# A change to a kernel

A Trainium2 kernel in raw Bass. Each change is traced through the code before it is run; then its result is given, and at the end why.

## The inputs

From the reference program:

~~~python
D_MODEL = 1024
BATCH = 1
SEQ = 256
DEPTH = 2
DEC_BATCH = 1
DEC_SEQ = 32
PAST_LEN = 256
CHUNK = 64
MIX_W = 256
N_BRANCH = 4
NORM_EPS = 1e-6
A_HEADS = 4
A_HEAD = 64
A_DECAY_LORA = 32
A_AAA_LORA = 32
A_GATE_LORA = 64
A_GN_EPS = 64e-5
A_SIZES = (MIX_W, MIX_W, MIX_W, A_DECAY_LORA, A_AAA_LORA, A_GATE_LORA)
A_PROJ = sum(A_SIZES)
B_HEADS = 4
B_HEAD = 64
B_IDX_HEADS = 4
B_IDX_DIM = 32
B_TOPK = 256
B_QBLOCK = 128
B_SIZES = (B_HEADS * B_HEAD, B_HEAD, B_HEAD, B_IDX_HEADS * B_IDX_DIM, B_IDX_DIM, B_IDX_HEADS)
B_PROJ = sum(B_SIZES)
C_GROUPS = 4
C_GROUP_W = MIX_W // C_GROUPS
C_WINDOWS = (2, 4, 8, 16)
C_STATE = max(C_WINDOWS) - 1
D_HEADS = 4
D_KV_HEADS = 2
D_GROUP = D_HEADS // D_KV_HEADS
D_HEAD = 64
WINDOW = 128
D_SIZES = (D_HEADS * D_HEAD, D_KV_HEADS * D_HEAD, D_KV_HEADS * D_HEAD)
D_PROJ = sum(D_SIZES)
GATE_PROJ = N_BRANCH * D_MODEL
TOP_SIZES = (A_PROJ, B_PROJ, MIX_W, D_PROJ, GATE_PROJ)
P_IN = sum(TOP_SIZES)
REL_BUCKETS = 32
REL_MAX_DIST = 128
~~~

The reference program's inputs, by name, type and shape:

~~~text
x_prompt: float32 [1, 256, 1024]
x_sample: float32 [1, 32, 1024]
state_a_shift: float32 [2, 1, 1, 896]
state_a_wkv: float32 [2, 1, 4, 64, 64]
cache_b_k: float32 [2, 1, 256, 64]
cache_b_v: float32 [2, 1, 256, 64]
cache_b_idx: float32 [2, 1, 256, 32]
state_c_pool: float32 [2, 1, 15, 256]
cache_d_k: float32 [2, 1, 128, 2, 64]
cache_d_v: float32 [2, 1, 128, 2, 64]
norm_mix: float32 [2, 1024]
w_in: float32 [2, 1024, 6308]
a_mu: float32 [2, 896]
a_w0: float32 [2, 256]
a_w2: float32 [2, 32, 256]
a_a0: float32 [2, 256]
a_a2: float32 [2, 32, 256]
a_g2: float32 [2, 64, 256]
a_kk: float32 [2, 4, 64]
a_ka: float32 [2, 4, 64]
a_rk: float32 [2, 4, 64]
a_ln_w: float32 [2, 4, 64]
a_ln_b: float32 [2, 4, 64]
b_qn: float32 [2, 64]
b_kn: float32 [2, 64]
c_w: float32 [2, 4, 64, 64]
c_scale: float32 [2, 256]
d_qn: float32 [2, 64]
d_kn: float32 [2, 64]
d_sink: float32 [2, 4]
rel_bias: float32 [32, 8]
w_branch: float32 [2, 4, 256, 1024]
w_out: float32 [2, 1024, 1024]
norm_ffn: float32 [2, 1024]
f_gate: float32 [1, 1024, 2816]
f_up: float32 [1, 1024, 2816]
f_down: float32 [1, 2816, 1024]
router: float32 [1, 1024, 8]
e_gate: float32 [1, 8, 1024, 3584]
e_up: float32 [1, 8, 1024, 3584]
e_down: float32 [1, 8, 3584, 1024]
~~~

## The kernel

This version passes the check below. Parts that the changes do not touch are left out, as marked.

~~~python
from contextlib import ExitStack
import numpy as np
import concourse.bass as bass
from concourse import mybir
F32 = mybir.dt.float32
I32 = mybir.dt.int32
U32 = mybir.dt.uint32
ALU = mybir.AluOpType
ACT = mybir.ActivationFunctionType
AXX = mybir.AxisListType.X
P = 128
D = 1024
KD = D // P
TP, TS = 256, 32
T = TP + TS
# ... lines 16 to 20 left out
BLK = [(0, 128), (128, 128), (256, 32)]
# ... lines 22 to 24 left out
C0 = FF0 // P
C1 = FF1 // P
RING = 4
MIX = 22
SEL_P, SEL_S = 64, 72
EPS = 1e-6
# ... lines 31 to 39 left out
ARENA = 7168
# ... lines 41 to 69 left out
def build(nc, a, o):
    with ExitStack() as ctx:
# ... lines 72 to 82 left out
        ps = ctx.enter_context(nc.psum_tensor("ps", [P, 8, 512], F32))
        rel_row_dram = nc.dram_tensor("rel_row", [8, RELW], F32, kind="Internal")
        ring = sb("ring", RING * 3072)
        x_ = sb("x", KD * T)
        h_ = sb("h", KD * T)
        m_ = sb("m", KD * T)
# ... lines 89 to 109 left out
        rt_ = sb("t288", T)
# ... lines 111 to 120 left out
        t1_ = sb("t1", 2 * T)
# ... lines 122 to 124 left out
        arena = sb("arena", ARENA)
# ... lines 126 to 128 left out
        x, h, m, gate_a = (v3(t, KD, T) for t in (x_, h_, m_, ga_))
# ... lines 130 to 137 left out
        t288 = rt_[:, :]
        sig2 = v3(lw_, 2, T)
        log_w, rate, gate_g, kk, bonus, t1, bt, kt = (v3(t, 2, T) for t in (lw_, aa_, gg_, kk_, bonus_, t1_, bt_, kt_))
# ... lines 141 to 144 left out
        def c_(name, n=None, rows=P, off=0):
            a0 = CC[name] + off
            return const[0:rows, a0:a0 + n]
        def pv_(name, i=0, r0=0, r1=P):
            return pvec[r0:r1, PV[name] + i:PV[name] + i + 1]
        ident = c_("ident", 128)
        def cut(sizes):
# ... lines 152 to 156 left out
            return lambda name: arena[:, out[name][0]:out[name][0] + out[name][1]]
        rw = cut((("BM", 1024), ("KM", 1024), ("LM", 512), ("Pm", 512), ("AV", 512), ("TBK", 512), ("TV", 256),
                  ("Vm", 512), ("GH", 512), ("GM", 1024), ("QT", 256), ("AT", 512)))
        at_ = cut((("lg", 1152), ("bm", 1152), ("PT", 1024), ("work", 288), ("kdup", T), ("kirep", T), ("vB", 192),
# ... lines 161 to 181 left out
        work = at_("work")
# ... lines 183 to 206 left out
        def ring_full_at(n):
            return s[f"ring_full_{n % RING}"], 16 * (n // RING + 1)
        block = ctx.enter_context(nc.Block())
        @block.sync
        def _(sp):
            def load(n, src):
                sp.dma_start(slot[:, n % RING], src).then_inc(s[f"ring_full_{n % RING}"], 16)
            sp.dma_start(x_[:, :], a["xT"]).then_inc(s["x_in"], 16)
            sp.dma_start(const[:, :], a["const"]).then_inc(s["const_in"], 16)
            for l in range(L):
                for j in range(MIX):
                    n = 44 * l + j
                    if j >= RING:
                        sp.wait_ge(s["mix_free"], MIX * l + j - RING + 1)
                    elif l:
                        sp.wait_ge(s["down_full"], KD * (C0 - RING + j + 1))
                    load(n, a["w_mix"][n if l == 0 else MIX + j])
                if l == 0:
                    for c in range(C0):
                        if c == RING:
                            with sp.Fori(0, 4) as q:
                                for i in range(RING):
                                    sp.wait_ge(s["down_full"], KD * (RING * q + i + 1))
                                    load(MIX + i, a["w_ffn"][RING * (q + 1) + i])
                        if RING <= c < 5 * RING:
                            continue
                        if c < RING:
                            sp.wait_ge(s["mix_free"], MIX - RING + c + 1)
                        else:
                            sp.wait_ge(s["down_full"], KD * (c - RING + 1))
                        load(MIX + c, a["w_ffn"][c])
            with sp.Fori(0, NE * C1 // RING) as q:
                for i in range(RING):
                    sp.wait_ge(s["chunk_free"], RING * q + i + 1)
                    load(66 + i, a["w_exp"][RING * q + i])
            sp.wait_ge(s["npass_made"], 1)
            passes = sp.value_load(npass[0:1, 0:1], min_val=1, max_val=3)
            with sp.If(passes > 1):
                with sp.Fori(1, passes) as p:
                    with sp.Fori(0, NE * C1 // RING) as q:
                        for i in range(RING):
                            sp.wait_ge(s["chunk_free"], p * (NE * C1) + RING * q + i + 1)
                            load(66 + i, a["w_exp"][RING * q + i])
        @block.gpsimd
        def _(pool):
# ... lines 252 to 255 left out
            pool.dma_start(work[0:32, 0:8], a["rel_bias"]).then_inc(s["rel_in"], 16)
            pool.dma_start(arena[0:32, 1152:1152 + RELW], a["bucket"]).then_inc(s["rel_in"], 16)
            for l in range(L):
                if l:
                    pool.wait_ge(s["ffn0_done"], 1)
                for dst, name in ((pvec[:, :], "pvec"), (sink[:, :], "sink"), (shift[:, :], "shift"),
# ... lines 262 to 264 left out
                    pool.dma_start(dst, a[name][l]).then_inc(s["layer_in"], 16)
                pool.dma_start(zc[:, :, CP0 + TP:CS0], a["pool_state"][l]).then_inc(s["layer_in"], 16)
                if l == 0:
                    pool.wait_ge(s["rel_row_made"], 1)
                    pool.dma_start(rel_row_dram.ap(), arena[0:8, 0:RELW]).then_inc(s["rel_row_out"], 16)
# ... lines 270 to 275 left out
                pool.wait_ge(s["in_made"], 18 * (l + 1))
# ... lines 277 to 289 left out
            pool.dma_start(o["yT"], x_[:, :]).then_inc(s["out_done"], 16)
# ... lines 291 to 293 left out
        def _(pe):
# ... lines 295 to 297 left out
            def sheet(l, key):
                return slot[:, (44 * l + SHEET_AT[key] // 3) % RING, SHEET_AT[key] % 3, :]
            def take(l, key):
                if SHEET_AT[key] % 3 == 0:
                    pe.wait_ge(*ring_full_at(44 * l + SHEET_AT[key] // 3))
            def free_upto(first, l, k):
                to_mix = MIX - RING if l == L - 1 else MIX
                done = min(k // 3, to_mix) if freed[0] < to_mix else k // 3
                if done > freed[0]:
# ... lines 307 to 336 stand in the diff
            def lora_products():
                pe.wait_ge(s["lora_made"], n("lora_made"))
                pe.wait_ge(s["layer_in"], n("layer_in", 16 * 12))
                for j in range(2):
                    cj = slice(128 * j, 128 * j + 128)
                    mm(ps[:, 2 + j, 0:T], lora[0:32, cj], t1[0:32, 0], start=True, stop=True)
                    mm(ps[:, 4 + j, 0:T], lora[32:64, cj], zs[32:64, 6], start=True, stop=True)
                    i = mm(ps[:, 6 + j, 0:T], lora[64:128, cj], t1[64:128, 0], start=True, stop=True)
                i.then_inc(s["lora_full"], 1)
            def head_sums(src, bank, made, signal):
                if made:
                    pe.wait_ge(s[made], n(made))
                for j in range(2):
                    i = mm(ps[:, bank + j, 0:T], c_("sum64", 128), src[:, j], start=True, stop=True)
                i.then_inc(s[signal], 1)
            def qk_norm():
                pe.wait_ge(s["qk_sq"], n("qk_sq"))
                for t in range(6):
                    i = mm(ps[:, 2 + t, 0:T], c_("sum64", 128), rstd[:, t], start=True, stop=True)
# ... lines 356 to 361 left out
            def attn_prep():
                pe.wait_ge(s["qk_made"], n("qk_made"))
                pe.wait_ge(s["y_2_made"], n("y_2_made"))
                mm(ps[:, 2, 0:T], c_("twice", 128, 64), zq[0:64, 2], start=True, stop=True)
                mm(ps[:, 3, 0:T], c_("four", 128, 32), zk[0:32], start=True, stop=True)
                for b, (t0, nt) in enumerate(BLK):
                    for q, src in enumerate((zq[:, 2], zv, zk)):
                        i = nc.tensor.transpose(ps[0:nt, 4 + q, 128 * b:128 * b + 128], src[:, t0:t0 + nt], ident)
                i.then_inc(s["prep_full"], 1)
                pe.wait_ge(s["prep_made"], n("prep_made", 2))
            def flip_table():
                pe.wait_ge(s["table_in"], 16 * 8)
                for hh in range(8):
                    if hh >= 4:
                        pe.wait_ge(s["flip_made"], hh - 3)
                    mm(ps[:, 2 + hh % 4, :], c_("flip", 128), T_rel[:, hh, :], start=True, stop=True) \
                        .then_inc(s["flip_full"], 1)
                pe.wait_ge(s["flip_made"], 8)
            def index_scores(b):
                t0, nt = BLK[b]
                nk = (128, 256, 288)[b]
                for hh in range(4):
                    r = slice(32 * hh, 32 * hh + 32)
                    q = zi[r, t0:t0 + nt]
                    if b < 2:
                        i = mm(ps[0:nt, 2 + hh, 0:nk], q, kirep[r, 0:nk], start=True, stop=True)
                    else:
                        mm(ps[0:nt, 2 + hh, 0:256], q, kic[r, :], start=True, stop=True)
                        i = mm(ps[0:nt, 2 + hh, 256:288], q, kirep[r, t0:t0 + nt], start=True, stop=True)
                i.then_inc(s["idx_full"], 1)
                pe.wait_ge(s["idx_read"], n("idx_read"))
            def logits(kind, b):
                t0, nt = BLK[b]
                nk = (128, 256)[b] if b < 2 else 0
                for hh in range(4):
                    j, par = hh // 2, hh % 2
                    r = slice(64 * par, 64 * par + 64)
                    q = zq[r, j + (0 if kind == "B" else 3), t0:t0 + nt]
# ... lines 400 to 403 left out
                    else:
                        w = 256 if kind == "B" else 128
                        mm(ps[0:nt, 2 + hh, 0:w], q, kc, start=True, stop=True)
                        i = mm(ps[0:nt, 2 + hh, w:w + 32], q, k[:, t0:t0 + nt], start=True, stop=True)
                i.then_inc(s["lg_full"], 1)
            def weighted(kind, b):
                t0, nt = BLK[b]
# ... lines 411 to 415 left out
                for kb, (k0, nk) in enumerate(kbs):
                    for hh in range(4):
                        bank = 6 + kb if b < 2 else 6
                        c0 = 128 * hh if b < 2 else 128 * kb + 32 * hh
                        i = nc.tensor.transpose(ps[0:nk, bank, c0:c0 + nt], lg[0:nt, hh, k0:k0 + nk], ident[0:nt, 0:nt])
# ... lines 421 to 433 left out
            def merge(l, br, d0, d1):
                for d in range(d0, d1):
                    k0 = 32 * l + KD * (2, 3, 1, 0).index(br) + d
                    key = ("branch", br, d // 4)
                    if d % 4 == 0:
                        take(l, key)
                    bank = 1
# ... lines 441 to 446 left out
                    else:
                        bank = d % 2
                        pe.wait_ge(s["merged"], k0 - (d > 0))
                    w = sheet(l, key).rearrange("p (d k c) -> p d k c", d=4, k=2)
                    for k in range(2):
                        i = mm(ps[:, bank, 0:T], w[:, d % 4, k, :], y[br][:, k], start=(k == 0), stop=(k == 1))
                    i.then_inc(s["br_full"], 1)
            def out_tiles(l):
                pe.wait_ge(s["merged"], 32 * (l + 1))
                for d in range(KD):
                    if d >= 2:
                        pe.wait_ge(s["out_added"], KD * l + d - 1)
                    col_tile(l, ("out", d), d % 2, "out_full")
            def rwkv_block(b):
                t0, nt = BLK[b]
                tk = slice(t0, t0 + nt)
# ... lines 463 to 465 left out
                for bank, lhs in ((2, bt), (4, kt)):
                    for hh in range(4):
                        j, r = hh // 2, slice(64 * (hh % 2), 64 * (hh % 2) + 64)
                        i = mm(ps[0:nt, bank + hh % 2, 2 * nt * j:2 * nt * j + 2 * nt].rearrange("p (c t) -> p c t", c=2),
# ... lines 470 to 476 left out
                for bank, (s0, s1) in ((2, (AR[:, :, 0], zs[:, 4:6])), (3, (bt, kt))):
                    for q, src in enumerate((s0, s1)):
                        for j in range(2):
                            i = nc.tensor.transpose(ps[0:nt, bank, 256 * q + 128 * j:256 * q + 128 * j + 128],
                                                    src[:, j, tk], ident)
# ... lines 482 to 552 left out
                        i = mm(ps[:, 6, nt * j + cs * c:nt * j + cs * c + cs], SS[:, si, j, :], QT[:, j, cs * c:cs * c + cs],
                               start=False, stop=(c == nch - 1))
                i.then_inc(s["O_full"], 1)
# ... lines 556 to 573 stand in the diff
                    for d in range(KD):
                        if not (static and 8 * c + d < 4):
# ... lines 576 to 582 stand in the diff
                with pe.Fori(0, 4) as q:
                    for i in range(RING):
                        gu(i, 16 * q + ring_full_at(MIX + RING + i)[1])
                        down(4 * q + 3 + i, (3 + i) % 4, False)
                for c in (19, 20):
# ... lines 588 to 596 stand in the diff
                        i = mm(ps[0:nt, 0, 8 * b:8 * b + 8], h[:, k, t0:t0 + nt], router[:, k, :],
                               start=(k == 0), stop=(k == KD - 1))
                i.then_inc(s["rt_full"], 1)
                for b, (t0, nt) in enumerate(BLK):
                    for half in range(2):
                        if 2 * b + half >= 2:
                            pe.wait_ge(s["htm_made"], 2 * b + half - 1)
                        for k in range(4):
                            i = nc.tensor.transpose(ps[0:nt, 1 + half, 128 * k:128 * k + 128],
                                                    h[:, 4 * half + k, t0:t0 + nt], ident)
# ... lines 607 to 609 left out
                for b, (t0, nt) in enumerate(BLK):
                    for b2 in range(b + 1):
                        n2 = BLK[b2][1]
                        i = mm(ps[0:nt, 0, 8 * b:8 * b + 8], c_("before" if b2 == b else "ones", nt, n2), rmem[0:n2, b2],
                               start=(b2 == 0), stop=(b2 == b))
                for b2 in range(3):
                    n2 = BLK[b2][1]
                    i = mm(ps[:, 0, 32:40], c_("ones", 128, n2), rmem[0:n2, b2], start=(b2 == 0), stop=(b2 == 2))
# ... lines 618 to 620 left out
                def gather(it):
                    pe.wait_ge(s["route_made"], it + 1)
                    for half in range(2):
                        for k in range(4):
                            for b, (t0, nt) in enumerate(BLK):
# ... lines 626 to 637 left out
                def expert(it, before, first, last):
                    g0 = pe.snap(it * C1)
                    def gu(r, c, i):
                        sem, landed = ring_full_at(66 + c)
                        pe.wait_ge(sem, 16 * (it * (C1 // RING) + r) + landed)
                        ffn_gu(66 + i, [ps[:, i % 2, 0:CAP], ps[:, i % 2, CAP:2 * CAP]], hg, "egu_full")
# ... lines 644 to 651 left out
                    gu(0, 0, 0)
                    gu(0, 1, 1)
# ... lines 654 to 656 left out
                    for b, (t0, nt) in enumerate(BLK):
                        i = nc.tensor.transpose(ps[0:CAP, 6, t0:t0 + nt], Gw[0:nt, b, :], ident[0:nt, 0:nt])
                    i.then_inc(s["sel_full"], 1)
                    for c in (1, 2):
                        gu(0, c + 1, c + 1)
                        down(0, c, c)
                    with pe.Fori(0, C1 // RING - 1) as r:
                        for i in range(RING):
                            gu(r, RING + i, i)
# ... lines 666 to 670 left out
                with pe.Fori(0, passes) as p:
# ... lines 672 to 674 left out
                    with pe.Fori(1, NE - 1) as e:
                        before = pe.snap(p * NE + e - 1)
                        expert(pe.snap(before + 1), before, False, False)
                    it7 = pe.snap(p * NE + NE - 1)
                    expert(it7, pe.snap(p * NE + NE - 2), False, True)
                    scatter(it7)
            pe.wait_ge(s["rel_in"], 32)
            mm(ps[0:8, 1, 0:512], work[0:32, 0:8], arena[0:32, 1152:1664], start=True, stop=True)
            mm(ps[0:8, 2, 0:128], work[0:32, 0:8], arena[0:32, 1664:1792], start=True, stop=True).then_inc(s["rel_full"], 1)
            pe.wait_ge(s["const_in"], 16)
            pe.wait_ge(s["state_zero"], 1)
            pe.wait_ge(s["rel_row_made"], 1)
# ... lines 687 to 704 stand in the diff
                for kind, br in (("D", 2), ("B", 3)):
                    for b in range(3):
                        if kind == "B":
# ... lines 708 to 714 left out
                    rwkv_block(b)
                head_sums(oT, 2, None, "mu_full")
                head_sums(t1, 4, "oc_sq", "var_full")
# ... lines 718 to 724 stand in the diff
                if l == 0:
                    dense()
                else:
                    experts()
        @block.scalar
# ... lines 730 to 738 stand in the diff
                dest = [za[:, t] for t in range(7)] + [zq[:, 0], zq[:, 1], zq[:, 2], zi, zk, None, None, zq[:, 3],
                                                      zq[:, 4], zq[:, 5], zv]
                for t in range(18):
                    act.wait_ge(s["in_full"], n("in_full"))
                    if dest[t] is not None:
                        fn(dest[t], ps[:, t % 2, 0:T], ACT.Copy).then_inc(s["in_made"], 1)
# ... lines 745 to 756 stand in the diff
                    fn(log_w[:, j], ps[:, 2 + j, 0:T], ACT.Sigmoid, bias=pv_("a_w0", j))
                    fn(rate[:, j], ps[:, 4 + j, 0:T], ACT.Sigmoid, bias=pv_("a_a0", j))
                fn(gate_g, ps[:, 6:8, 0:T], ACT.Copy).then_inc(s["lora_read"], 1)
                act.wait_ge(s["kk_raw"], n("kk_raw"))
                fn(t1, kk, ACT.Square).then_inc(s["kk_sq"], 1)
            def gates_a(d0, d1):
                for d in range(d0, d1):
                    act.wait_ge(s["ga_full"], n("ga_full"))
                    fn(gate_a[:, d], ps[:, d % 2, 0:T], ACT.Sigmoid).then_inc(s["ga_made"], 1)
            def kk_root():
                act.wait_ge(s["kk_ms"], n("kk_ms"))
                fn(bonus, bonus, ACT.Sqrt).then_inc(s["kk_rt"], 1)
            def decays():
                act.wait_ge(s["logs_made"], n("logs_made"))
                fn(W, logsum, ACT.Exp)
                fn(Winv, logsum, ACT.Exp, scale=-1.0)
                fn(log_w, log_w, ACT.Exp).then_inc(s["w_made"], 1)
# ... lines 774 to 782 left out
            def index_relu(b):
                t0, nt = BLK[b]
# ... lines 785 to 788 left out
            def exps(kind, b):
                t0, nt = BLK[b]
# ... lines 791 to 798 left out
            def turn_out(kind, b):
                t0, nt = BLK[b]
# ... lines 801 to 810 left out
                fn(y[1 if kind == "B" else 3][:, :, t0:t0 + nt], ps[:, 2, 0:2 * nt].rearrange("p (j t) -> p j t", j=2),
# ... lines 812 to 819 left out
            def rwkv_block(b):
                t0, nt = BLK[b]
# ... lines 822 to 826 left out
                for c in range(nch):
                    if nch == 2:
                        fn(Vm[0:nt, c], ps[0:nt, 2, 256:512], ACT.Copy, scale=c_("half", 1, nt, c))
# ... lines 830 to 845 left out
                fn(oT[:, :, t0:t0 + nt], ps[:, 6, 0:2 * nt].rearrange("p (j t) -> p j t", j=2), ACT.Copy) \
                    .then_inc(s["O_up"], 1)
            def head_norm():
                act.wait_ge(s["oc_made"], n("oc_made"))
                fn(t1, oT, ACT.Square).then_inc(s["oc_sq"], 1)
                act.wait_ge(s["var_eps"], n("var_eps"))
                fn(kk, kk, ACT.Sqrt).then_inc(s["gn_rt"], 1)
            def dense():
                with act.Fori(0, C0 // 2) as q:
                    for i in range(2):
                        act.wait_ge(s["gu_full"], 2 * q + i + 1)
                        fn(sg[:, i], ps[:, 2 * i, 0:T], ACT.Silu).then_inc(s["sg_made"], 1)
            def experts():
                for b, (t0, nt) in enumerate(BLK):
# ... lines 860 to 892 left out
                with act.Fori(0, passes) as p:
                    it0 = act.snap(p * NE)
                    gathered(it0)
                    expert(it0, True, False)
                    with act.Fori(1, NE - 1) as e:
                        expert(act.snap(p * NE + e), False, False)
                    expert(act.snap(p * NE + NE - 1), False, True)
                    result(act.snap(p * NE + NE))
# ... lines 901 to 917 stand in the diff
                        act.wait_ge(s["flip_full"], hh + 1)
                        fn(T_rel[:, hh, :], ps[:, 2 + hh % 4, :], ACT.Copy).then_inc(s["flip_made"], 1)
                for kind, br in (("D", 2), ("B", 3)):
# ... lines 921 to 924 left out
                        sigmoids(l, br, (0, 3, 6)[b], (3, 6, 8)[b])
                        turn_out(kind, b)
                for b in range(3):
# ... lines 928 to 934 stand in the diff
            n = Seen()
            v = nc.vector
            steps = [0]
            def then(ins):
                steps[0] += 1
                ins.then_inc(s["dve_step"], 1)
                dve.wait_ge(s["dve_step"], steps[0])
            def norm(gain, ffn):
                dve.wait_ge(s["ms_full"], n("ms_full"))
                v.tensor_scalar(t288, ps[:, 0, 0:T], EPS, None, ALU.add).then_inc(s["ms_eps"], 1)
# ... lines 945 to 952 stand in the diff
                    dve.wait_ge(s["shift_out"], 16)
                for k, t in enumerate((TP - 1, T - 1)):
                    i = v.tensor_copy(ends[:, 7 * k:7 * k + 7], za[:, :, t])
# ... lines 956 to 959 left out
                for k in range(7):
                    i = v.scalar_tensor_tensor(zs[:, k], zs[:, k], pv_("a_mu", k), za[:, k], ALU.mult, ALU.add)
                i.then_inc(s["zs_made"], 1)
                dve.wait_ge(s["zs_made"], l + 1)
                for j in range(2):
                    i = v.tensor_scalar(kk[:, j], zs[:, 2 + j], pv_("a_kk", j), None, ALU.mult)
                i.then_inc(s["kk_raw"], 1)
            def rwkv_vectors(l):
                dve.wait_ge(s["lora_read"], n("lora_read"))
                then(v.tensor_scalar(log_w, log_w, -INV_SQRT_E, None, ALU.mult))
                for j in range(2):
                    i = v.tensor_tensor_scan(logsum[:, j], c_("reset", T), log_w[:, j], 0.0, ALU.mult, ALU.add)
                then(i)
                v.tensor_tensor(log_w, logsum, log_w, ALU.subtract).then_inc(s["logs_made"], 1)
                for j in range(2):
                    i = v.tensor_scalar(bt[:, j], rate[:, j], -1.0, pv_("a_ka", j), ALU.add, ALU.mult)
                then(i)
                then(v.scalar_tensor_tensor(zs[:, 2:4], bt, 1.0, zs[:, 2:4], ALU.add, ALU.mult))
                dve.wait_ge(s["kk_full"], n("kk_full"))
                v.tensor_scalar(bonus, ps[:, 2:4, 0:T], 1e-24, None, ALU.max).then_inc(s["kk_ms"], 1)
                for j in range(2):
                    i = v.scalar_tensor_tensor(t1[:, j], zs[:, j], pv_("a_rk", j), zs[:, 2 + j], ALU.mult, ALU.mult)
                i.then_inc(s["rk_made"], 1)
                dve.wait_ge(s["kk_rt"], n("kk_rt"))
                then(v.reciprocal(bonus, bonus))
                then(v.tensor_tensor(kk, kk, bonus, ALU.mult))
                dve.wait_ge(s["w_made"], n("w_made"))
                v.tensor_tensor(AR[:, :, 1], zs[:, 0:2], W, ALU.mult)
                v.scalar_tensor_tensor(AR[:, :, 0], kk, -1.0, log_w, ALU.mult, ALU.mult)
                then(v.tensor_tensor(bt, kk, rate, ALU.mult))
                v.tensor_tensor(bt, bt, Winv, ALU.mult)
                v.tensor_tensor(kt, zs[:, 2:4], Winv, ALU.mult)
                dve.wait_ge(s["rk_full"], n("rk_full"))
                v.tensor_tensor(bonus, ps[:, 4:6, 0:T], zs[:, 4:6], ALU.mult).then_inc(s["rwkv_in"], 1)
            def qk_norm():
                dve.wait_ge(s["qk_full"], n("qk_full"))
                v.tensor_scalar(rstd, ps[:, 2:8, 0:T], 1.0 / HD, EPS, ALU.mult, ALU.add).then_inc(s["qk_read"], 1)
                dve.wait_ge(s["qk_rt"], n("qk_rt"))
                then(v.reciprocal(rstd, rstd))
                for t, gain in enumerate(("b_qn", "b_qn", "b_kn", "d_qn", "d_qn", "d_kn")):
                    r1 = 64 if t == 2 else P
                    i = v.scalar_tensor_tensor(zq[0:r1, t], zq[0:r1, t], pv_(gain, 0, 0, r1), rstd[0:r1, t], ALU.mult,
# ... lines 1002 to 1007 stand in the diff
                lo, hi = slice(0, 64), slice(64, 128)
                then(v.tensor_tensor(pa[:, :, 1:ZC], zc[:, :, 1:ZC], zc[:, :, 0:ZC - 1], ALU.add))
                then(v.tensor_tensor(pb[:, :, 3:ZC], pa[:, :, 3:ZC], pa[:, :, 1:ZC - 2], ALU.add))
                then(v.tensor_tensor(pa[:, 1, 7:ZC], pb[:, 1, 7:ZC], pb[:, 1, 3:ZC - 4], ALU.add))
                then(v.tensor_tensor(pb[hi, 1, 15:ZC], pa[hi, 1, 15:ZC], pa[hi, 1, 7:ZC - 8], ALU.add))
                for r, buf in ((lo, pa), (hi, pb)):
                    first = buf[r, :, CST:CST + 16]
                    i = v.tensor_tensor(first, first, const[r, CC["cnt"]:CC["cnt"] + 32].rearrange("p (j t) -> p j t", j=2),
                                        ALU.mult)
                then(i)
                for r, buf in ((lo, pa), (hi, pb)):
                    for j in range(2):
# ... lines 1020 to 1025 stand in the diff
                    i = v.tensor_scalar(y[2][:, j, TP:T], ps[:, 2 + j, CS0 - CST:ZC - CST], pv_("c_scale", j), None, ALU.mult)
                i.then_inc(s["y_2_made"], 1)
            def prep():
# ... lines 1029 to 1035 left out
            def choose(b):
                t0, nt = BLK[b]
                nk = (128, 256, 288)[b]
                w = work[0:nt, 0:nk]
                dve.wait_ge(s["idx_read"], n("idx_read"))
                w0 = wi[0:nt, b, 0:1]
                if b < 2:
                    then(v.scalar_tensor_tensor(w, lg[0:nt, 0, 0:nk], w0, c_("adm", nk, nt, 128 * b), ALU.mult, ALU.add))
                else:
                    then(v.tensor_scalar(w, lg[0:nt, 0, 0:nk], w0, None, ALU.mult))
                for hh in range(1, 4):
                    then(v.scalar_tensor_tensor(w, lg[0:nt, hh, 0:nk], wi[0:nt, b, hh:hh + 1], w, ALU.mult, ALU.add))
# ... lines 1048 to 1051 left out
            def scores(kind, b):
                t0, nt = BLK[b]
# ... lines 1054 to 1056 left out
                if kind == "B":
                    mask = work[0:nt, 0:nk].unsqueeze(1).to_broadcast([nt, 4, nk])
                elif b < 2:
                    mask = c_("win", nk, nt, 128 * b).unsqueeze(1).to_broadcast([nt, 4, nk])
                else:
                    mask = None
                if mask is not None:
                    then(v.tensor_tensor(bm[0:nt, :, 0:nk], rel, mask, ALU.add))
# ... lines 1065 to 1067 left out
                then(v.scalar_tensor_tensor(z, ps[0:nt, 2:6, 0:nk], 0.125, rel, ALU.mult, ALU.add))
                then(v.tensor_reduce(mx[0:nt], z, AXX, ALU.max))
                if kind == "D":
                    then(v.tensor_tensor(mx[0:nt], mx[0:nt], sink[0:nt, :], ALU.max))
                    then(v.tensor_scalar(nm[0:nt], mx[0:nt], -1.0, None, ALU.mult))
                    v.tensor_tensor(es[0:nt], sink[0:nt, :], nm[0:nt], ALU.add).then_inc(s["lg_made"], 1)
                else:
                    v.tensor_scalar(nm[0:nt], mx[0:nt], -1.0, None, ALU.mult).then_inc(s["lg_made"], 1)
            def probs(kind, b):
                t0, nt = BLK[b]
                nk = (128, 256, 288 if kind == "B" else 160)[b]
                dve.wait_ge(s["exp_made"], n("exp_made"))
                if kind == "D":
                    then(v.tensor_tensor(sm[0:nt], sm[0:nt], es[0:nt], ALU.add))
# ... lines 1082 to 1084 left out
            def merge(l, br, d0, d1):
                for d in range(d0, d1):
                    k = KD * (2, 3, 1, 0).index(br) + d
                    dve.wait_ge(s["br_full"], n("br_full"))
                    if br == 0:
                        g, bank = gate_a[:, d], d % 2
                    else:
                        dve.wait_ge(s["sig_made"], n("sig_made"))
                        g, bank = sig2[:, k % 2], 1
                    if br == 2:
                        v.tensor_tensor(m[:, d], g, ps[:, bank, 0:T], ALU.mult).then_inc(s["merged"], 1)
                    else:
                        then(v.tensor_tensor(g, g, ps[:, bank, 0:T], ALU.mult))
                        v.tensor_tensor(m[:, d], m[:, d], g, ALU.add).then_inc(s["merged"], 1)
            def rwkv_block(b):
                t0, nt = BLK[b]
# ... lines 1101 to 1105 left out
                for bank, dst, signal in ((2, BM, "BM_made"), (4, KM, "dve_step")):
                    dve.wait_ge(s["wBK_full"], n("wBK_full"))
                    for par in range(2):
                        i = v.tensor_tensor(dst[0:nt, par::2, :, 0:nt],
                                            ps[0:nt, bank + par, 0:4 * nt].rearrange("p (j c t) -> p j c t", j=2, c=2),
                                            upper4, ALU.mult)
                    if signal == "BM_made":
# ... lines 1113 to 1117 left out
                for par in range(2):
                    v.tensor_tensor(LM[0:nt, par::2, 0:nt], ps[0:nt, 6 + par, 0:2 * nt].rearrange("p (j t) -> p j t", j=2),
                                    c_("lower", nt, nt).unsqueeze(1).to_broadcast([nt, 2, nt]), ALU.mult)
                v.tensor_tensor(Pm[0:nt, :, 0:nt], BM[0:nt, :, 0, 0:nt],
                                ident[0:nt, 0:nt].unsqueeze(1).to_broadcast([nt, 4, nt]), ALU.add).then_inc(s["P_up"], 1)
                n("P_up")
                for lv in range(1, levels + 1):
# ... lines 1125 to 1128 left out
                    v.tensor_tensor(Pm[0:nt, :, 0:nt], Pm[0:nt, :, 0:nt],
                                    ps[0:nt, 6, 0:4 * nt].rearrange("p (h t) -> p h t", h=4), ALU.add) \
# ... lines 1131 to 1140 left out
                v.tensor_tensor(AT[:, 0:nch].rearrange("p c j k -> p (c j) k"),
                                ps[:, 4, 0:256 * nch].rearrange("p (c k) -> p c k", c=2 * nch),
                                ident.unsqueeze(1).to_broadcast([P, 2 * nch, P]), ALU.add).then_inc(s["AT_up"], 1)
# ... lines 1144 to 1151 left out
            def head_norm():
                dve.wait_ge(s["mu_full"], n("mu_full"))
                v.scalar_tensor_tensor(oT, ps[:, 2:4, 0:T], -1.0 / HD, oT, ALU.mult, ALU.add).then_inc(s["oc_made"], 1)
                dve.wait_ge(s["var_full"], n("var_full"))
                v.tensor_scalar(kk, ps[:, 4:6, 0:T], 1.0 / HD, GN_EPS, ALU.mult, ALU.add).then_inc(s["var_eps"], 1)
# ... lines 1157 to 1164 left out
            def add_out():
                for d in range(KD):
                    dve.wait_ge(s["out_full"], n("out_full"))
                    v.tensor_tensor(x[:, d], x[:, d], ps[:, d % 2, 0:T], ALU.add).then_inc(s["out_added"], 1)
            def dense():
# ... lines 1170 to 1172 left out
                def add(c, first):
                    for d in range(KD):
                        dve.wait_ge(s["down_full"], KD * c + d + 1)
                        if not first:
                            dve.wait_ge(s["ffn_added"], KD * c + d - KD + 1)
                        v.tensor_tensor(x[:, d], x[:, d], ps[:, 4 + d % 4, 0:T], ALU.add).then_inc(s["ffn_added"], 1)
# ... lines 1179 to 1186 left out
                dve.wait_ge(s["ffn_added"], KD * C0)
            def routing():
# ... lines 1189 to 1205 left out
                for b, nt in rows:
                    i = v.tensor_scalar(rtmp[0:nt, 4 + b:5 + b], rtmp[0:nt, b:b + 1], 1.0, None, ALU.add)
# ... lines 1208 to 1214 left out
                for b, nt in rows:
                    io = c_("iota", NE, nt)
# ... lines 1217 to 1222 left out
                for b, nt in rows:
                    v.scalar_tensor_tensor(rwt[0:nt, b], rl[0:nt, b], rtmp[0:nt, 12 + b:13 + b], rwt[0:nt, b], ALU.mult,
                                           ALU.add)
                    i = v.tensor_tensor(rmem[0:nt, b], rmem[0:nt, b], rl[0:nt, b], ALU.add)
                i.then_inc(s["member_made"], 1)
                dve.wait_ge(s["rank_full"], 1)
                for b, nt in rows:
                    i = v.scalar_tensor_tensor(rpos[0:nt, b], r3[0:nt, b], 1.0, rmem[0:nt, b], ALU.add, ALU.mult)
                then(i)
                for b, nt in rows:
                    v.tensor_scalar(rpos[0:nt, b], rpos[0:nt, b], -1.0, None, ALU.add)
                then(v.tensor_reduce(rtmp[:, 0:1], ps[:, 0, 32:40], AXX, ALU.max))
                then(v.tensor_scalar(rtmp[:, 1:2], rtmp[:, 0:1], float(CAP), 1.0, ALU.is_gt, ALU.add))
                then(v.scalar_tensor_tensor(rtmp[:, 2:3], rtmp[:, 0:1], 2.0 * CAP, rtmp[:, 1:2], ALU.is_gt, ALU.add))
                v.tensor_copy(npass[:, :], rtmp[:, 2:3]).then_inc(s["npass_made"], 1)
            def experts():
# ... lines 1239 to 1241 left out
                def route(e):
                    for b, (t0, nt) in enumerate(BLK):
                        io = c_("iota", CAP, nt)
# ... lines 1245 to 1255 left out
                def add_result(before):
                    for d in range(KD):
                        dve.wait_ge(s["sc_full"], KD * before + d + 1)
                        v.tensor_tensor(x[:, d], x[:, d], ps[:, 2 + d % 2, 0:T], ALU.add).then_inc(s["moe_added"], 1)
# ... lines 1260 to 1280 left out
                with dve.Fori(0, passes) as p:
# ... lines 1282 to 1290 left out
                    result(dve.snap(p * NE + NE))
                    add_result(it7)
                    for b, (t0, nt) in enumerate(BLK):
                        i = v.tensor_scalar(rpos[0:nt, b], rpos[0:nt, b], -float(CAP), None, ALU.add)
                    i.then_inc(s["pass_done"], 1)
                    dve.wait_ge(s["pass_done"], p + 1)
            dve.wait_ge(s["rel_full"], 1)
            then(v.tensor_copy(arena[0:8, 0:512], ps[0:8, 1, 0:512]))
            v.tensor_copy(arena[0:8, 512:640], ps[0:8, 2, 0:128]).then_inc(s["rel_row_made"], 1)
            dve.wait_ge(s["const_in"], 16)
            dve.wait_ge(s["x_in"], 16)
            for l in range(L):
                dve.wait_ge(s["layer_in"], 16 * 12 * (l + 1))
                norm("norm_mix", False)
                if l:
# ... lines 1306 to 1313 stand in the diff
                for kind, br in (("D", 2), ("B", 3)):
                    for b in range(3):
                        if kind == "B":
# ... lines 1317 to 1320 left out
                for b in range(3):
                    merge(l, 1, (0, 3, 6)[b], (3, 6, 8)[b])
                    rwkv_block(b)
                head_norm()
                merge(l, 0, 0, 8)
                add_out()
                norm("norm_ffn", True)
                if l == 0:
                    dense()
                    v.tensor_copy(t288, t288).then_inc(s["ffn0_done"], 1)
                else:
                    experts()
            v.tensor_copy(t288, t288).then_inc(s["y_done"], 1)
def constants():
# ... lines 1335 to 1341 left out
    put("mean_d", np.full((P, P), 1.0 / D))
# ... lines 1343 to 1376 left out
def kernel(**inputs):
# ... lines 1378 to 1393 left out
    mix = np.zeros((L, 3 * MIX, P, 1024), np.float32)
    for l in range(L):
# ... lines 1396 to 1406 left out
        for n, key in enumerate(SHEETS):
            if key[0] == "in":
                mix[l, n] = cols(tiles[key[1]])[0]
            elif key[0] == "gate":
                c0 = 2212 + D * key[1] + P * key[2]
                mix[l, n] = cols(w[:, c0:c0 + P])[0]
            elif key[0] == "branch":
                wb = f["w_branch"][l, key[1]]
                if key[1] == 3:
                    wb = wb[dperm]
                wb = wb[:, 512 * key[2]:512 * key[2] + 512]
                mix[l, n] = wb.reshape(2, P, 4, P).transpose(1, 2, 0, 3).reshape(P, 1024)
            else:
                mix[l, n] = cols(f["w_out"][l][:, P * key[1]:P * key[1] + P])[0]
    A["w_mix"] = mix.reshape(L * MIX, 3, P, 1024).transpose(0, 2, 1, 3)
# ... lines 1422 to 1489 left out
~~~

## The check

Each version is built for the chip and then run in the instruction-level simulator with its race detector on. The run must end, and the outputs must be finite and agree with the reference within bounds. A version can fail by a data race, a semaphore race, a deadlock, NaN or inf, wrong values, a read of memory that it has not written, or a refusal by the build. The simulator fills memory that was never written with NaN and refuses most reads of bytes that still belong to an earlier tile.

## Change 1, to the kernel above

~~~diff
--- before.py
+++ after.py
@@ -307,30 +307,32 @@
                     first.then_inc(s["mix_free" if freed[0] < to_mix else "chunk_free"], done - freed[0])
                     freed[0] = done
             def norm_mean():
-                pe.wait_ge(s["sq_made"], n("sq_made"))
                 for k in range(KD):
-                    i = mm(ps[:, 0, 0:T], c_("mean_d", 128), m[:, k], start=(k == 0), stop=(k == KD - 1))
+                    pe.wait_ge(s["sq_made"], n("sq_made"))
+                    i = mm(ps[:, 0, 0:T], c_("mean_d", 128), h[:, k], start=(k == 0), stop=(k == KD - 1))
                 i.then_inc(s["ms_full"], 1)
-            def col_tile(l, key, bank, signal, keep=0):
+            def col_tile(l, key, bank, signal, keep=0, h_waits=False):
                 take(l, key)
                 w = sheet(l, key).rearrange("p (k c) -> p k c", k=KD)
                 src = m if key[0] == "out" else h
                 for k in range(KD):
+                    if h_waits:
+                        pe.wait_ge(s["h_made"], n("h_made"))
                     i = mm(ps[:, bank, 0:T], w[:, k, :], src[:, k], start=(k == 0), stop=(k == KD - 1))
                     if k == 0:
                         free_upto(i, l, SHEET_AT[key] - keep)
                 i.then_inc(s[signal], 1)
-            def in_tiles(l):
-                pe.wait_ge(s["h_made"], n("h_made"))
-                for t in range(18):
+            def in_tiles(l, t0, t1):
+                for t in range(t0, t1):
                     if t >= 2:
                         pe.wait_ge(s["in_made"], 18 * l + t - 1)
-                    col_tile(l, ("in", t), t % 2, "in_full")
-                pe.wait_ge(s["in_made"], 18 * l + 18)
+                    col_tile(l, ("in", t), t % 2, "in_full", h_waits=(t == 0))
             def gates_a(l, d0, d1):
                 for d in range(d0, d1):
                     if d >= 2:
                         pe.wait_ge(s["ga_made"], KD * l + d - 1)
+                    else:
+                        pe.wait_ge(s["in_made"], 18 * l + 17 + d)
                     col_tile(l, ("gate", 0, d), d % 2, "ga_full")
                 if d1 == KD:
                     pe.wait_ge(s["ga_made"], KD * l + KD)
@@ -556,18 +558,20 @@
                 if b != 0:
                     pe.wait_ge(s["S_up"], n("S_up"))
                 pe.wait_ge(s["O_up"], n("O_up"))
-            def ffn_gu(nring, banks, src, signal):
+            def ffn_gu(nring, banks, src, signal, h_waits=False):
                 w0 = slot[:, nring % RING, 0, :].rearrange("p (k c) -> p k c", k=KD)
                 w1 = slot[:, nring % RING, 1, :].rearrange("p (k c) -> p k c", k=KD)
                 for w, out in ((w0, banks[0]), (w1, banks[1])):
                     for k in range(KD):
+                        if h_waits and w is w0:
+                            pe.wait_ge(s["h_made"], n("h_made"))
                         i = mm(out, w[:, k, :], src[:, k], start=(k == 0), stop=(k == KD - 1))
                 i.then_inc(s[signal], 1)
             def dense():
-                pe.wait_ge(s["h_made"], n("h_made"))
-                def gu(i, landed):
+                def gu(i, landed, h_waits=False):
                     pe.wait_ge(s[f"ring_full_{(MIX + i) % RING}"], landed)
-                    ffn_gu(MIX + i, [ps[:, 2 * (i % 2), 0:T], ps[:, 2 * (i % 2) + 1, 0:T]], h, "gu_full")
+                    ffn_gu(MIX + i, [ps[:, 2 * (i % 2), 0:T], ps[:, 2 * (i % 2) + 1, 0:T]], h, "gu_full",
+                           h_waits)
                 def down(c, i, static):
                     pe.wait_ge(s["hT_made"], c + 1)
                     w = slot[:, (MIX + i) % RING, 2, :]
@@ -576,7 +580,7 @@
                             pe.wait_ge(s["ffn_added"], 8 * c + d - 3)
                         mm(ps[:, 4 + d % 4, 0:T], w[:, 128 * d:128 * d + 128], hT[:, i % 2], start=True, stop=True) \
                             .then_inc(s["down_full"], 1)
-                gu(0, ring_full_at(MIX)[1])
+                gu(0, ring_full_at(MIX)[1], h_waits=True)
                 for c in range(3):
                     gu(c + 1, ring_full_at(MIX + c + 1)[1])
                     down(c, c, True)
@@ -588,9 +592,8 @@
                     gu((c + 1) % 4, ring_full_at(MIX + c + 1)[1])
                     down(c, c % 4, True)
                 down(21, 1, True)
-                pe.wait_ge(s["ffn_added"], KD * C0)
             def experts():
-                pe.wait_ge(s["h_made"], n("h_made"))
+                pe.wait_ge(s["h_made"], n("h_made", KD))
                 pe.wait_ge(s["router_in"], 16)
                 for b, (t0, nt) in enumerate(BLK):
                     for k in range(KD):
@@ -687,18 +690,21 @@
             for l in range(L):
                 freed[0] = 0
                 norm_mean()
-                in_tiles(l)
+                in_tiles(l, 0, 10)
                 lora_products()
-                gates_a(l, 0, 4)
+                in_tiles(l, 10, 12)
                 pe.wait_ge(s["lora_read"], n("lora_read"))
                 head_sums(t1, 2, "kk_sq", "kk_full")
-                gates_a(l, 4, 6)
+                in_tiles(l, 12, 15)
                 head_sums(t1, 4, "rk_made", "rk_full")
-                gates_a(l, 6, 8)
+                in_tiles(l, 15, 18)
+                gates_a(l, 0, 2)
                 pe.wait_ge(s["rwkv_in"], n("rwkv_in"))
                 qk_norm()
+                gates_a(l, 2, 4)
                 pe.wait_ge(s["qk_read"], n("qk_read"))
                 pool_products()
+                gates_a(l, 4, 8)
                 attn_prep()
                 if l == 0:
                     flip_table()
@@ -718,7 +724,6 @@
                 pe.wait_ge(s["y_0_made"], n("y_0_made"))
                 merge(l, 0, 0, 8)
                 out_tiles(l)
-                pe.wait_ge(s["out_added"], KD * (l + 1))
                 mm(ps[:, 7, 0:1], ident, const[:, 0:1], start=True, stop=True) \
                     .then_inc(s["chunk_free" if l == L - 1 else "mix_free"], MIX - freed[0])
                 norm_mean()
@@ -730,9 +735,10 @@
         def _(act):
             n = Seen()
             fn = nc.scalar.activation
-            def norm(ready):
-                act.wait_ge(*ready)
-                fn(m_[:, :], x_[:, :], ACT.Square).then_inc(s["sq_made"], 1)
+            def norm(name, value, step):
+                for k in range(KD):
+                    act.wait_ge(s[name], value + step * k)
+                    fn(h[:, k], x[:, k], ACT.Square).then_inc(s["sq_made"], 1)
                 act.wait_ge(s["ms_eps"], n("ms_eps"))
                 fn(t288, t288, ACT.Sqrt).then_inc(s["rms_made"], 1)
             def in_tiles(l):
@@ -745,12 +751,21 @@
                     else:
                         fn(zc[:, t - 12, CP0:CP0 + TP], ps[:, t % 2, 0:TP], ACT.Copy)
                         fn(zc[:, t - 12, CS0:ZC], ps[:, t % 2, TP:T], ACT.Copy).then_inc(s["in_made"], 1)
+                    if t == 8:
+                        lora_in()
+                    if t == 9:
+                        lora_out()
+                    if t == 12:
+                        kk_root()
+                    if t == 13:
+                        decays()
                 act.wait_ge(s["in_made"], 18 * (l + 1))
                 fn(rstd, zq, ACT.Square).then_inc(s["qk_sq"], 1)
-            def rwkv_vectors():
+            def lora_in():
                 act.wait_ge(s["zs_made"], n("zs_made"))
                 fn(t1[0:32, 0], zs[0:32, 6], ACT.Tanh)
                 fn(t1[64:128, 0], zs[64:128, 6], ACT.Sigmoid).then_inc(s["lora_made"], 1)
+            def lora_out():
                 act.wait_ge(s["lora_full"], n("lora_full"))
                 act.wait_ge(s["layer_in"], n("layer_in", 16 * 12))
                 for j in range(2):
@@ -901,17 +916,16 @@
             act.wait_ge(s["const_in"], 16)
             act.wait_ge(s["rel_row_made"], 1)
             for l in range(L):
-                norm((s["x_in"], 16) if l == 0 else (s["ffn_added"], KD * C0))
+                if l == 0:
+                    norm("x_in", 16, 0)
+                else:
+                    norm("ffn_added", KD * (C0 - 1) + 1, 1)
                 if l:
                     act.wait_ge(s["out_done"], 160)
                 in_tiles(l)
-                rwkv_vectors()
-                gates_a(0, 4)
-                kk_root()
-                gates_a(4, 6)
-                decays()
-                gates_a(6, 8)
+                gates_a(0, 2)
                 qk_root()
+                gates_a(2, 8)
                 prep()
                 if l == 0:
                     for hh in range(8):
@@ -928,7 +942,7 @@
                     sigmoids(l, 1, (0, 3, 6)[b], (3, 6, 8)[b])
                     rwkv_block(b)
                 head_norm()
-                norm((s["out_added"], KD * (l + 1)))
+                norm("out_added", KD * l + 1, 1)
                 dense() if l == 0 else experts()
         @block.vector
         def _(dve):
@@ -945,8 +959,8 @@
                 dve.wait_ge(s["rms_made"], n("rms_made"))
                 then(v.reciprocal(t288, t288))
                 for k in range(KD):
-                    i = v.scalar_tensor_tensor(h[:, k], x[:, k], pv_(gain, k), t288, ALU.mult, ALU.mult)
-                i.then_inc(s["h_made"], 1)
+                    v.scalar_tensor_tensor(h[:, k], x[:, k], pv_(gain, k), t288, ALU.mult, ALU.mult) \
+                        .then_inc(s["h_made"], 1)
             def time_shift(l):
                 dve.wait_ge(s["in_made"], 18 * l + 7)
                 if l:
@@ -1002,6 +1016,7 @@
                                                ALU.mult)
                 i.then_inc(s["qk_made"], 1)
             def pooling(l):
+                dve.wait_ge(s["in_made"], 18 * l + 14)
                 if l == 0:
                     dve.wait_ge(s["pad_zero"], 1)
                     dve.wait_ge(s["rel_row_out"], 16)
@@ -1020,6 +1035,7 @@
                         i = v.scalar_tensor_tensor(pa[r, j, CST:ZC], buf[r, j, CST:ZC], const[r, CC["rw"] + j:CC["rw"] + j + 1],
                                                    zc[r, j, CST:ZC], ALU.mult, ALU.subtract)
                 i.then_inc(s["pooled"], 1)
+            def pool_out():
                 dve.wait_ge(s["pool_full"], n("pool_full"))
                 for j in range(2):
                     v.tensor_scalar(y[2][:, j, 0:TP], ps[:, 2 + j, 0:TP], pv_("c_scale", j), None, ALU.mult)
@@ -1306,8 +1322,9 @@
                     dve.wait_ge(s["out_done"], 160)
                 time_shift(l)
                 rwkv_vectors(l)
+                pooling(l)
                 qk_norm()
-                pooling(l)
+                pool_out()
                 prep()
                 if l == 0:
                     dve.wait_ge(s["flip_made"], 8)
~~~

### Trace

1. The diff, in order.
 - PE `norm_mean`: one `sq_made` wait per k, reads `h` instead of `m`, writes bank 0.
 - `col_tile`/`in_tiles`: `h_made` per k in tile 0; tiles by range; the final `in_made` wait moves into `gates_a`.
 - `ffn_gu`/`dense`: `h_made` per k in the first w0 pass; the closing `ffn_added` wait goes. `experts` waits for KD counts.
 - PE main loop: input tiles interleaved with lora and head sums, gates later; the `out_added` wait of KD*(l+1) after `out_tiles` goes.
 - ACT: squares x into `h` per tile; lora, `kk_root` and `decays` move inside the tile loop.
 - DVE: `h_made` per tile; `pooling` moves before `qk_norm` with an `in_made` wait, `pool_out` after.

2. Counts of `h_made`. Each norm gives 8. PE takes values 1..8 in tile 0 of layer 0, 9..16 in the first gu of dense, 17..24 in tile 0 of layer 1, and `n("h_made", KD)` gives 32 in experts. In dense the w1 loop follows the w0 loop, so all eight tiles are awaited before it. The counts agree.

3. Does `h` as scratch get overwritten too soon? For the FFN norm, ACT writes `h[:, 0]` after `out_added` >= 8l+1. That add follows out tile 0 on PE, which follows all gate matmuls reading `h`; TensorE matmuls complete in program order per the Trainium skill's TensorE page. For layer 1, ACT awaits `ffn_added` >= 8*21+1 = 169, following `down(21)` tile 0 and every gu. DVE overwrites `h` only after `rms_made`, which follows `ms_eps` and `ms_full`, the latter on the last read of the squares. All three directions are ordered.

4. Are the reads of `x` ordered? Square k waits for count base+k, which is the add of tile k, for both `out_added` (8l+1+k) and `ffn_added` (169+k). In layer 0 `x_in` is 16 throughout. Closed.

5. Interleaving, layer 0. PE tile 9 needs `in_made` 8; ACT reaches 9 after tile 8, then `lora_in` awaits `zs_made`. DVE makes that from `in_made` 7, independent of later tiles. PE issues tile 9, then lora products after `lora_made`. ACT takes tile 9, count 10, then `lora_out` awaits `lora_full`. Tiles 10 and 11 need 9 and 10, both available. `kk_sq` comes from `lora_out`, and PE awaits `lora_read` before reusing banks 2 and 3.

6. Later part. Tile 12 needs 11, tile 13 needs 12, tile 14 needs 13; ACT gives 13 before `kk_root` blocks. `kk_ms` depends on `kk_full`, issued by PE before tile 12. `decays` after tile 13 needs `logs_made`, which DVE gives before `kk_full`. `rk_made` precedes DVE's `kk_rt` wait. Tile 15 needs 14, tile 16 needs 15, tile 17 needs 16; each follows. Gate 0 needs 17 (tile 16 out of bank 0) and gate 1 needs 18 (bank 1). No cycle.

7. QK and pool. ACT runs `qk_sq`, two gates, then `qk_root`; PE runs gates 0 and 1, awaits `rwkv_in`, then `qk_norm`. DVE's `pooling` needs `in_made` 14 and, in layer 0, `rel_row_out`, whose source was filled earlier. Then DVE reads banks 2..7 and signals `qk_read`, before `pool_products` reuses 2 and 3. Gates 2..7 use `ga_made` d-1. Whether `pa`/`pb` share bytes with `rstd` is in left-out lines; no verdict rests on it.

8. Sheets. PE still consumes inputs 0..17 and then gates 0..7, so `take` and `free_upto` see the same order. Closed.

9. Removed `ffn_added` wait. Does layer 1's `norm_mean` hit a bank still read? Down sums use banks 4..7; bank 0 was last filled by gu of chunk 20, and chunk 20's `hT_made` 21 is awaited before `down(20)`. The first square waits for the add of `down(21)`. Bank 0 is free.

10. Removed `out_added` wait. `out_tiles` writes bank `d % 2`: tiles 0, 2, 4, 6 in bank 0. Each is read by `v.tensor_tensor(x[:, d], x[:, d], ps[:, d % 2, 0:T], ALU.add)`. PE's last wait is at d=7: `out_added` >= 8l+6, i.e. tiles 0..5. Then come the dummy matmul to bank 7, with no wait, and `norm_mean`. Its k=0 matmul writes `ps[:, 0, 0:T]` with start=True after the first `sq_made` of this norm. What does that count imply?

11. In layer 0 the FFN norm's first square is `sq_made` 9, issued after `out_added` >= 1. It says nothing of tile 6, whose add is `out_added` 7. The wait for `sq_made` 15 (k=6) would cover it, but six matmuls have by then written bank 0. `merged`, `y_0_made` and the sheet semaphores are older or unrelated. So PE's write of bank 0 at k=0 and DVE's read of tile 6 from bank 0 have no ordering. Tile 7's eight matmuls normally give DVE time, but that is duration only. The PSUM page of the Trainium skill says a TensorE write against a VectorE read of one bank and quadrant must be guarded by semaphore.

12. Does a later bank use add anything? The first gu writes banks 0 and 1 only after `h_made`, which follows every DVE add. Only the norm sum is exposed, in both layers.

13. Weighing: counts, scratch lifetime and interleaving hold. The unguarded pair is DVE's read of out tile 6 in bank 0 against the first mean matmul. It is a missing order on every schedule, although the likely timing separates them, so some doubt remains about whether the detector reports it. The forecast is a data race in the FFN norm of layer 0.

Verdict before the run: it fails with a data race (chance of passing: 24 in 100).

### Result

The version failed with a data race.

~~~text
PsumBankConflict: PSUM bank conflict (core 0): DVE READ(ps) and the earlier PE WRITE(ps) both use PSUM bank 0, partitions 0-31, and nothing orders them: the earlier instruction is PE instruction #1049 and engine DVE is only synchronized with PE instructions through #1039.
Prior Instruction I-1689 :  PE Matmult wait:S[sq_made]>=9 out=[dt.float32@ps_set:[[4096, 128], [1, 288]]] in=[dt.float32@h_set:[[2304, 128], [1, 288]], dt.float32@const_set+128:[[2628, 128], [1, 128]]] start_tensor_calc=True stop_tensor_calc=False tile_size=(128, 128) tile_position=(0, 0) 
Current Instruction I-5903 : DVE TensorTensor wait:S[out_full]>=7 out=[dt.float32@x_set+1728:[[2304, 128], [1, 288]]] in=[dt.float32@x_set+1728:[[2304, 128], [1, 288]], dt.float32@ps_set:[[4096, 128], [1, 288]]] op=AluOpType.add  update:S[out_added]++1
~~~

## Trying a fix

Steps 10 and 11 found it. PE's earlier write waits only for `sq_made` >= 9; DVE's read of bank 0 follows `out_full` >= 7, tile 6. PE needs `out_added` >= `KD * l + 7` before `norm_mean`; tile 7, in bank 1, needs no wait there.

~~~diff
--- before.py
+++ after.py
@@ -727,4 +727,5 @@
                 mm(ps[:, 7, 0:1], ident, const[:, 0:1], start=True, stop=True) \
                     .then_inc(s["chunk_free" if l == L - 1 else "mix_free"], MIX - freed[0])
+                pe.wait_ge(s["out_added"], KD * l + 7)
                 norm_mean()
                 if l == 0:
~~~

The count 8l+7 is reached when DVE has read tile 6, the last one in bank 0, so the first mean matmul comes after it in both layers. DVE needs only `out_full` for that add, which PE has already issued, so no cycle arises. Bank 1 is next written after `h_made`. Layer 0's mixing ran before the message; a fault confined to dense or layer 1, in left-out lines, is the remaining risk. Chance of passing: 90 in 100.

The patched version passed the check.

The run confirms that the added `out_added` wait orders the pair and that no second fault shows in the simulator; it was not run on a chip. The patch cures the fault. It gives up part of the overlap: no mean matmul starts before tile 6 is added, and only the add of tile 7 may still be outstanding. Summing in a free bank other than 0 and 1, in both PE `norm_mean` and DVE `norm`, would be another place to mend.

## Why change 1 failed

The deciding rule is in the message and on the Trainium skill's PSUM page: two engines on one bank and quadrant need a semaphore between them. Before the change two waits gave it: PE's `pe.wait_ge(s["out_added"], KD * (l + 1))`, and the single square issued after all 8 adds. By that page an overlap on a chip raises `PSUM_COLLISION` and corrupts reads; the start=True matmul could also overwrite tile 6 before it is added.

The trace in hindsight. The forecast was right. Steps 10 and 11 decided it, and they hold; the pair is in layer 0, as step 13 forecast. The result settles step 13's doubt whether the detector reports the pair. Its guess that "the likely timing separates them" gets no support, since the message calls the PE write the earlier instruction. Step 7 left the overlap of `pa`/`pb` with `rstd` open; the patched version keeps the new order of `pooling` and `qk_norm` and passed, so the check finds no fault there, though the layout stays in left-out lines. Step 12's exposure in layer 1 follows from the same code, though no message reports it, and the added wait covers both layers.

To carry over. When a whole-tensor step is split into per-tile waits and a full drain wait is removed, compare the count implied by the first tile's wait with the count that frees the PSUM bank being written next.
